# A change to a kernel

A Trainium2 kernel in raw Bass. Each change is traced through the code before it is run; then its result is given, and at the end why.

## The inputs

From the reference program:

~~~python
D_MODEL = 1024
BATCH = 1
SEQ = 512
DEPTH = 2
CHUNK = 64
SB_BLOCK = 128
EPS = 1e-6
GLA_HEADS = 4
GLA_HEAD_K = 64
GLA_HEAD_V = 128
GLA_DK = GLA_HEADS * GLA_HEAD_K
GLA_DV = GLA_HEADS * GLA_HEAD_V
GLA_GATE_RANK = 16
GLA_GATE_NORMALIZER = 16.0
SB_HEADS = 8
SB_HEAD_DIM = 64
SB_D = SB_HEADS * SB_HEAD_DIM
MIX_WIDTH = GLA_DV + SB_D
IN_WIDTH = 2 * GLA_DK + 2 * GLA_DV + GLA_GATE_RANK + 3 * SB_D
CONV_WIDTH = 31
D_FF = -(-8 * D_MODEL // (3 * 256)) * 256
N_EVEN = (DEPTH + 1) // 2
N_ODD = DEPTH // 2
N_MIXERS = 2
HEAD_DIM = 64
V_DIM = 2 * HEAD_DIM
N_HEADS = D_MODEL // V_DIM
QK_WIDTH = N_HEADS * 2 * HEAD_DIM
V_WIDTH = N_HEADS * V_DIM
ROT_DIM = HEAD_DIM // 4
ROPE_THETA = 500000.0
Q_BLOCK = 128
CONV_WIDTH_2 = 3
CONV_DIM = D_MODEL
D_FF_2 = 4 * D_MODEL
N_ATTN = (DEPTH + 1) // 2
N_CONV = DEPTH // 2
_drawn_inputs = setup_inputs
def setup_inputs(seed=0):
    out = dict(first_inputs(seed))
    for name, value in second_inputs(seed + 1).items():
        if name != "x":
            out[name + "_2"] = value
    return out
def setup_inputs(seed=0):
    import zlib
    import numpy as np
    out = dict(_drawn_inputs(seed))
    spreads = {}
    factors = {'hy_sb_q_norm': 4.013,
     'hy_sb_k_norm': 4.421,
     'attn_lambda_q2_2': 7.912,
     'attn_lambda_k2_2': 6.676,
     'attn_subln_g_2': 4.758,
     'norm_mixer_post_2': 3.661,
     'norm_mlp_pre_2': 3.684,
     'norm_mlp_post_2': 3.978,
     'attn_lambda_q1_2': 64.0,
     'attn_lambda_k1_2': 8.0}
    for name, (base, spread) in spreads.items():
        noise = np.random.default_rng([zlib.crc32(name.encode()), seed]).standard_normal(out[name].shape)
        drawn = base * np.exp(spread * noise) if base else spread * noise
        out[name] = __import__('jax').numpy.asarray(drawn.astype(out[name].dtype))
    for name, factor in factors.items():
        out[name] = (out[name] * factor).astype(out[name].dtype)
    return out
~~~

## The kernel

This version passes the check below. Parts that the changes do not touch are left out, as marked.

~~~python
from contextlib import ExitStack
import numpy as np
import concourse.bass as bass
from concourse import mybir
F32 = mybir.dt.float32
F32R = mybir.dt.float32r
ACT = mybir.ActivationFunctionType
ALU = mybir.AluOpType
AX = mybir.AxisListType
P = 128
T = 512
D = 1024
KB = D // P
TB = T // P
# ... lines 15 to 17 left out
RING = 4
PART = D // 2
WARM = 5
AHEAD = 2
TAPS = 31
SHIFTS = 4
GROUPS = (5, 5, 5, 5, 5, 5, 6, 7)
TAP_GROUPS = max(GROUPS)
TAPS_PE = SHIFTS * TAP_GROUPS
# ... lines 27 to 32 stand in the diff
PIVOT = 2
CENTERED = 5
FF_GROUPS = (8, 8, 6)
MLP_GROUPS = 4
SB_HEADS, DA_HEADS, GLA_HEADS = 8, 8, 4
SB_PAIRS = SB_HEADS // 2
# ... lines 39 to 41 left out
T_GV, T_GR, T_SV, T_SB, T_WO = 4, 8, 12, 16, 24
# ... lines 43 to 51 left out
T_SC = T_MLP0 + 64
# ... lines 53 to 78 left out
DO_ENDS = [q for q, (n, k) in enumerate(DO_UNITS) if k == KB - 1 or k == EARLY - 1 and n < KB - 1]
class Tile:
    def __init__(self, n, rounds=0):
        self.n, self.rounds = n, rounds
        self.slot = n % RING
    def plus(self, d):
        return Tile(self.n + d, self.rounds)
    @property
    def count(self):
        return self.rounds * RING + (self.n + 1)
    @property
    def loaded(self):
        return self.rounds * 16 + 16 * (self.n // RING + 1)
def build(nc, x_t, stream, w_glr, w_gate, vecs, consts, taps, out_t):
    with ExitStack() as ctx:
# ... lines 94 to 97 left out
        ps = ctx.enter_context(nc.psum_tensor("ps", [P, 8, 512], F32))
        flat = ps[:].rearrange("p b c -> p (b c)")
        h = sb("h", [P, KB, T])
        xh, xl = sb("xh", [P, KB, T], F32R), sb("xl", [P, KB, T], F32R)
# ... lines 102 to 104 left out
        yh, yl = sb("yh", [P, KB, T], F32R), sb("yl", [P, KB, T], F32R)
        raw = sb("raw", [P, RING, D])
        whi, wlo = sb("whi", [P, RING, D], F32R), sb("wlo", [P, RING, D], F32R)
# ... lines 108 to 113 left out
        rrow = sb("rrow", [P, T])
        lncol = sb("lncol", [P, TB])
        rcol = sb("rcol", [P, TB])
        nlam = sb("nlam", [P, 1])
        lamt = sb("lamt", [P, 2, 2])
        def cst(name, rows=slice(None), cols=None):
            a, n = _consts[name]
            return const[rows, a:a + (cols or n)]
# ... lines 122 to 129 left out
        def arena(**shapes):
            scope = ExitStack()
            with scope:
                return {k: scope.enter_context(nc.sbuf_tensor(k, [P] + list(v[:-1] if v[-1] is F32R else v),
                                                              F32R if v[-1] is F32R else F32))
                        for k, v in shapes.items()}
        A = {}
# ... lines 137 to 144 stand in the diff
                           sl=(2, 1280), sp=(2, 1280), spl=(2, 1280, F32R)))
            A.update(arena(_sraw=(2, T), _ssq=(2, T), _srr=(2, T), _sqn=(2, T), _vp=(TB, P), _pad2=(256,),
                           sph=(2, 1280, F32R)))
        A.update(arena(tg=(2, T), ts=(2, T), tu=(2, T), th=(2, T)))
        A.update(arena(t3=(2, T), ub=(2, T + PAD), u4=(3, SHIFTS, COPY), cv=(KB, T), mu=(T,), s1=(T,)))
        A.update(arena(dv=(TB, D), draw=(2, T), dsh=(2, T), dq=(2, 2, T), vh=(2, TB, P), ex=(2, 2, T),
                       da=(2, T), aT=(1280,), dot=(T,), nm=(2, 2), sm=(2, 2), rc=(2, 2),
                       r1=(2, 1)))
        A.update(arena(m=(KB, T), mr=(2, T), mh=(2, T), cb=(2, T), cc=(2, T), cx=(2, T), uc=(2, T + 2),
                       cy=(2, T)))
        loaded = [sem(f"weight_loaded{s}") for s in range(RING)]
        whi_ready = sem("whi_ready")
        wlo_ready = sem("wlo_ready")
        tile_done = sem("tile_done")
        evac_done = sem("evac_done")
        x_in = [sem(f"x_in{k}") for k in range(KB)]
        small_in = [sem(f"small_in{k}") for k in range(4)]
        part_in = [sem(f"part_in{j}") for j in range(RING)]
        xh_ready, x_ready = sem("xh_ready"), sem("x_ready")
# ... lines 164 to 167 left out
        ln_ready, rrow_ready, rcol_ready = sem("ln_ready"), sem("rrow_ready"), sem("rcol_ready")
        lncol_ready = sem("lncol_ready")
        h_added = sem("h_added")
        h_added_pool = sem("h_added_pool")
        h_summed = sem("h_summed")
        h_added_act = sem("h_added_act")
        post_t = sem("post_t")
        stored = sem("stored")
        S = {}
        def s(name):
# ... lines 178 to 184 stand in the diff
                  "sb_o sb_yh sb_yl "
                  "taps_in u4_in0 u4_in1 u4_in2 pw_t1 pw_t2 pw_sg pw_u pw_zero u4_act u4_pool cv_pe cv_chain cv_done piv_sum piv_mm piv_ready cen_ready cen_sq "
                  "ln_s1 ln_acc mean_mm mean_neg mean_sq ln_var cen_again ln_t ln_s "
                  "lam_p lam_s lam_e lam_ready "
                  "da_sh da_shs da_rc da_qn da_vh da_s da_max da_exp da_rcp da_r1 da_t da_a da_T da_aT da_o da_sq da_sum "
                  "da_ln da_rr da_ot do_part do_sum sc_u sc_y sc_zero").split():
# ... lines 191 to 201 left out
        ACC, at = {}, 0
# ... lines 203 to 213 left out
        def _(sp):
            for name in CREDITED:
                sp.sem_inc(s(name), CREDIT)
            pre = slice(_cols["pre"], _cols["pre"] + 64)
            sp.dma_start(vec[:, pre], vecs[:, pre]).then_inc(small_in[0], 16)
            def x_block(k):
                sp.dma_start(h[:, k], x_t[k * P:(k + 1) * P, :]).then_inc(x_in[k], 16)
            def first_part(k):
                j, c = k // 2, slice(k % 2 * PART, k % 2 * PART + PART)
                sp.dma_start(raw[:, j, c], stream[j, :, c]).then_inc(loaded[j] if k % 2 else part_in[j], 16)
# ... lines 224 to 233 stand in the diff
                sp.dma_start(raw[:, j], stream[bass.ds(r * RING + j, 1)].rearrange("a p c -> (a p) c"))\
                  .then_inc(loaded[j], 16)
            def spread(b):
                arrived = s(f"u4_in{b % 3}")
                sp.wait_ge(s("pw_u"), b + 1)
                if b >= 3:
                    sp.wait_ge(s("cv_pe"), 4 * (b - 2))
                for d in range(SHIFTS):
                    for i in range(4):
                        if b == KB - 1 and 4 * d + i >= LAST_SP:
                            continue
                        sp.dma_start(A["u4"][32 * d:32 * d + 32, b % 3, i], A["ub"][32 * i:32 * i + 32, b % 2, d:d + COPY])\
# ... lines 246 to 249 left out
            sp.wait_ge(tile_done, T_PW1)
# ... lines 251 to 263 left out
            for k in range(KB):
                if k in LAST_PE:
                    sp.wait_ge(h_added_act, LAST_PE.index(k) + 1)
                elif k in LAST_DVE:
                    sp.wait_ge(h_added, 8 * 3 + LAST_DVE.index(k) + 1)
                else:
                    sp.wait_ge(h_added_pool, LAST_POOL.index(k) + 1)
                sp.dma_start(out_t[k * P:(k + 1) * P, :], h[:, k]).then_inc(stored, 16)
            sp.wait_ge(stored, 16 * KB)
        @block.scalar
        def _(act):
            def split_hi(t):
                if t.n + RING >= NT:
                    return
                a = t.plus(RING)
                act.wait_ge(loaded[a.slot], a.loaded)
                act.wait_ge(tile_done, t.count)
                act.activation(whi[:, a.slot], raw[:, a.slot], ACT.Copy).then_inc(whi_ready, 1)
# ... lines 282 to 288 left out
            def pre_block(name, k):
                act.activation(xh[:, k], h[:, k], ACT.Copy, scale=col("pre", 8 * PRE[name] + k)).then_inc(xh_ready, 1)
                square_block(name, k, h[:, k])
            def inv_rms(name, n, preload=True, bank=4, out=None):
                if preload:
                    act.preload_act_table_set(LN_EXP)
                act.wait_ge(sum_ready, SUM[name] + 1)
                if SUM[name]:
                    act.wait_ge(rrow_ready, SUM[name])
                act.activation(lnb[:], ps[:, bank], ACT.Ln, scale=1.0 / n, bias=EPS).then_inc(ln_ready, 1)
                act.wait_ge(ln_ready, SUM[name] + 1)
                act.activation(rrow[:] if out is None else out, lnb[:], ACT.Exp, scale=-0.5).then_inc(rrow_ready, 1)
            def inv_rms_col(n, bank=5):
                act.wait_ge(colsum_ready, n)
                act.activation(lncol[:], ps[:, bank, 0:TB], ACT.Ln, scale=1.0 / D, bias=EPS).then_inc(lncol_ready, 1)
                act.wait_ge(lncol_ready, n)
                act.activation(rcol[:], lncol[:], ACT.Exp, scale=-0.5).then_inc(rcol_ready, 1)
            def down_tile(t, k, name):
                if name:
                    act.wait_ge(evac_done, t.count)
                    act.activation(xh[:, k], h[:, k], ACT.Copy, scale=col("pre", 8 * PRE[name] + k)).then_inc(xh_ready, 1)
                    split_hi(t)
                    square_block(name, k, h[:, k])
                else:
                    split_hi(t)
            def post_stage(which, name):
                for k in range(KB):
                    act.wait_ge(h_added, 8 * POST[which] + k + 1)
                    pre_block(name, k)
            act.preload_act_table_set(LN_EXP)
            def x_hi(k):
# ... lines 320 to 358 stand in the diff
                act.activation(A["sr"][:, j], A["sr"][:, j], ACT.Silu).then_inc(s("silu_r"), 1)
                split_hi(Tile(T_GR + j))
            for n in range(T_SV, T_SV + 2):
                split_hi(Tile(n))
            for hh in range(GLA_HEADS):
                act.wait_ge(s("go_ready"), hh + 1)
                if hh >= 2:
                    act.wait_ge(s("gsum_ready"), hh - 1)
                act.activation(A["gt"][:, (hh % 2) * T:(hh % 2 + 1) * T], ps[:, 4 + hh], ACT.Square)\
                   .then_inc(s("gsq_ready"), 1)
                if hh < 2:
                    split_hi(Tile(T_SV + 2 + hh))
            def gla_rms(hh):
# ... lines 372 to 374 left out
                act.activation(lnb[:], ps[:, 2 + hh % 2], ACT.Ln, scale=1.0 / P, bias=EPS).then_inc(s("gln_ready"), 1)
                act.wait_ge(s("gln_ready"), hh + 1)
                act.activation(A["S"][:, 2 * hh:2 * hh + 2].rearrange("p a j v -> p (a j v)"), lnb[:], ACT.Exp,
                               scale=-0.5).then_inc(s("grr_ready"), 1)
# ... lines 379 to 382 left out
            def rms_qk(p, c):
# ... lines 384 to 388 left out
                act.activation(lnb[:], ps[:, c], ACT.Ln, scale=1.0 / 64, bias=EPS).then_inc(s("sb_ln"), 1)
# ... lines 390 to 392 left out
                act.activation(A["srr"][:, c], lnb[:], ACT.Exp, scale=-0.5,
                               bias=float(-np.log(8.0)) if c == 0 else 0.0).then_inc(s("sb_rr"), 1)
            def soft_exp(p, hh):
                n, b = 2 * p + hh, 2 + 3 * hh
                act.wait_ge(s("sb_z"), n + 1)
                act.activation(A["sl"][:, hh], flat[:, b * 512:b * 512 + 1280], ACT.Abs).then_inc(s("sb_abs"), 1)
                act.wait_ge(s("sb_abs"), n + 1)
                act.activation(A["sl"][:, hh], A["sl"][:, hh], ACT.Exp, scale=-1.0).then_inc(s("sb_exp"), 1)
# ... lines 401 to 403 left out
            def soft_hi(p, hh):
                act.wait_ge(s("sb_sp"), 2 * p + hh + 1)
                act.activation(A["sph"][:, hh], A["sp"][:, hh], ACT.Copy).then_inc(s("sb_sph"), 1)
            def weights(p, hh):
                n, b = 2 * p + hh, 2 + 3 * hh
                act.wait_ge(s("sb_acc"), n + 1)
                act.activation(A["sl"][:, hh], flat[:, b * 512:b * 512 + 1280], ACT.Exp).then_inc(s("sb_w"), 1)
            def out_hi(p, hh):
                b, r = 0 if p < SB_PAIRS - 1 else 2 + 3 * hh, slice(64 * hh, 64 * hh + 64)
                act.wait_ge(s("sb_o"), 2 * p + hh + 1)
                act.activation(yh[r, 4 + p], ps[r, b], ACT.Copy).then_inc(s("sb_yh"), 1)
# ... lines 415 to 425 left out
            for hh in range(GLA_HEADS):
                act.wait_ge(s("gy_ready"), hh + 1)
                act.activation(yh[:, hh], A["gv"][:, hh], ACT.Copy).then_inc(yh_ready, 1)
# ... lines 429 to 453 left out
            def swiglu(f, t0, following):
                name = f"ff{f}"
                inv_rms(name, D)
                def up(g, i):
                    for u in (0, 1):
# ... lines 459 to 464 left out
                        act.activation(block_of(yh, i * 2 + u), A["th"][:, u],
                                       ACT.Copy).then_inc(yh_ready, 1)
# ... lines 467 to 499 left out
            for n in range(LAST_SP, LAST_SP + LAST_ACT):
                for d, i in (divmod(n, 4),):
                    act.activation(A["u4"][32 * d:32 * d + 32, (KB - 1) % 3, i],
                                   A["ub"][32 * i:32 * i + 32, (KB - 1) % 2, d:d + COPY], ACT.Copy).then_inc(s("u4_act"), 1)
# ... lines 504 to 508 left out
            act.activation(A["t3"][:, 1], ps[:, 7], ACT.Square, scale=1.0 / D).then_inc(s("mean_sq"), 1)
            act.wait_ge(s("ln_var"), 1)
            act.wait_ge(rrow_ready, SUM["lnvar"])
            act.activation(lnb[:], A["t3"][:, 0], ACT.Ln, bias=EPS).then_inc(ln_ready, 1)
            act.wait_ge(ln_ready, SUM["lnvar"] + 1)
            act.activation(rrow[:], lnb[:], ACT.Exp, scale=-0.5).then_inc(rrow_ready, 1)
            for k in range(KB):
# ... lines 516 to 521 left out
                act.activation(yh[:, k], A["u4"][:, 1, k % 2, 0:T], ACT.Copy).then_inc(yh_ready, 1)
# ... lines 523 to 526 left out
            for j in range(3):
                if j == 2:
                    act.wait_ge(s("lam_s"), 1)
                    act.activation(lamt[:, 1], ps[:, 2, 0:2], ACT.Exp).then_inc(s("lam_e"), 1)
# ... lines 531 to 535 left out
            def head_pair(i, before, fill):
# ... lines 537 to 543 left out
                def copy_T(e, u):
                    n, kv, at = 4 * e + u, (u + 1) * P, P * u * (u + 1) // 2
                    act.wait_ge(s("da_T"), i * 8 + (n + 1))
                    act.activation(A["aT"][:, at:at + kv], ps[:, 6, 0:kv], ACT.Copy).then_inc(s("da_aT"), 1)
# ... lines 548 to 550 left out
                def out_rms(done):
                    act.wait_ge(s("da_sum"), done)
                    act.activation(lnb[:], ps[:, 6], ACT.Ln, scale=1.0 / P, bias=EPS).then_inc(s("da_ln"), 1)
                    act.wait_ge(s("da_ln"), done + CREDIT)
                    act.activation(lnb[:], lnb[:], ACT.Exp, scale=-0.5).then_inc(s("da_rr"), 1)
# ... lines 556 to 639 left out
            def short_conv(i, done=0):
                for u in range(4):
# ... lines 642 to 645 left out
                    act.activation(block_of(yh, i * 4 + u), A["cy"][:, u % 2],
                                   ACT.Copy).then_inc(yh_ready, 1)
# ... lines 648 to 653 left out
            for n, k in enumerate(LAST_PE):
                act.wait_ge(h_summed, n + 1)
                act.activation(h[:, k], ps[:, LAST_BANK[k]], ACT.Copy).then_inc(h_added_act, 1)
        @block.vector
        def _(dve):
            def split_lo(t):
                if t.n + RING >= NT:
                    return
                a = t.plus(RING)
                dve.wait_ge(whi_ready, a.count)
                dve.tensor_tensor(wlo[:, a.slot], raw[:, a.slot], whi[:, a.slot].bitcast(F32), ALU.subtract)\
                   .then_inc(wlo_ready, 1)
            def pre_lo(name, k):
                dve.wait_ge(xh_ready, 8 * PRE[name] + k + 1)
                dve.scalar_tensor_tensor(xl[:, k], h[:, k], col("pre", 8 * PRE[name] + k), xh[:, k].bitcast(F32),
                                         ALU.mult, ALU.subtract).then_inc(x_ready, 1)
            def scaled(dst, t, bank):
                dve.wait_ge(tile_done, t.count)
                dve.tensor_tensor(dst, ps[:, bank], rrow[:], ALU.mult).then_inc(evac_done, 1)
# ... lines 673 to 696 left out
            def last_norm():
                a = 8 * POST["mlp1"]
                dve.wait_ge(rrow_ready, SUM["mlp1_post"] + 1)
                for k in range(KB):
                    t = ps[:, 6] if k in LAST_DVE else A["m"][:, k]
                    dve.scalar_tensor_tensor(t, A["m"][:, k], col("post", a + k), ps[:, 5], ALU.mult,
                                             ALU.mult).then_inc(post_t, 1)
                    if k in LAST_DVE:
# ... lines 705 to 723 stand in the diff
                    sq_sum("hyb", k - 1)
            sq_sum("hyb", KB - 1)
# ... lines 726 to 756 stand in the diff
            for j in range(4):
                scaled(A["sr"][:, j], Tile(T_GR + j), j)
                split_lo(Tile(T_GR + j))
            dve.wait_ge(s("dec_ready"), 1)
            for n in range(8):
                if n % 2 == 0:
# ... lines 763 to 767 left out
                        dve.tensor_copy(A["S"][:, n, j], upd).then_inc(s("state_ready"), 1)
                    else:
                        dve.wait_ge(s("state_ready"), 2 * (n - 1) + j + 1)
                        dve.scalar_tensor_tensor(A["S"][:, n, j], A["S"][:, n - 1, j], A["dec"][:, j, n:n + 1], upd,
                                                 ALU.mult, ALU.add).then_inc(s("state_ready"), 1)
# ... lines 773 to 775 left out
            for t in (2, 3, 0, 1):
                dve.tensor_scalar(A["sv"][:, t], ps[:, t], rcol[:, t:t + 1], None, ALU.mult).then_inc(evac_done, 1)
            split_lo(Tile(T_SB - 1))
            def gla_out(hh):
                dve.wait_ge(s("grr_ready"), hh + 1)
                dve.scalar_tensor_tensor(A["gv"][:, hh], ps[:, 4 + hh], col("gla"),
                                         A["S"][:, 2 * hh:2 * hh + 2].rearrange("p a j v -> p (a j v)"), ALU.mult,
                                         ALU.mult).then_inc(s("gt_ready"), 1)
                dve.wait_ge(s("gt_ready"), hh + 1)
                dve.wait_ge(s("silu_r"), 4)
                dve.tensor_tensor(A["gv"][:, hh], A["gv"][:, hh], A["sr"][:, hh], ALU.mult).then_inc(s("gy_ready"), 1)
# ... lines 787 to 797 left out
                dve.scalar_tensor_tensor(A["sp"][:, hh], flat[:, b * 512:b * 512 + 1280], 0.0, A["sl"][:, hh],
                                         ALU.max, ALU.add).then_inc(s("sb_sp"), 1)
            def soft_lo(p, hh):
                dve.wait_ge(s("sb_sph"), 2 * p + hh + 1)
                dve.tensor_tensor(A["spl"][:, hh], A["sp"][:, hh], A["sph"][:, hh].bitcast(F32), ALU.subtract)\
                   .then_inc(s("sb_spl"), 1)
# ... lines 804 to 818 left out
            for hh in range(GLA_HEADS):
                dve.wait_ge(yh_ready, hh + 1)
                dve.wait_ge(s("gy_ready"), hh + 1)
                dve.tensor_tensor(yl[:, hh], A["gv"][:, hh], yh[:, hh].bitcast(F32), ALU.subtract).then_inc(y_ready, 1)
# ... lines 823 to 895 left out
            def take_value(b):
                t = Tile(T_PW1 + 2 * b)
                dve.wait_ge(tile_done, t.count)
                dve.tensor_tensor(ps[:, t.slot], ps[:, t.slot], rrow[:], ALU.mult).then_inc(s("pw_t1"), 1)
                split_lo(t)
            def take_gate(b):
                t = Tile(T_PW1 + 2 * b + 1)
                dve.wait_ge(tile_done, t.count)
                dve.tensor_tensor(ps[:, t.slot], ps[:, t.slot], rrow[:], ALU.mult).then_inc(s("pw_t2"), 1)
# ... lines 905 to 1008 left out
            dve.tensor_scalar(A["mu"][:], ps[:, 7], -1.0 / D, None, ALU.mult).then_inc(s("mean_neg"), 1)
# ... lines 1010 to 1052 left out
            def rope(c, t, done, split=True):
# ... lines 1054 to 1062 left out
                dve.tensor_tensor(A["dsh"][:, c], A["dsh"][:, c], cst("sin"), ALU.mult).then_inc(s("da_shs"), 1)
# ... lines 1064 to 1167 left out
            def mlp(f, t0):
# ... lines 1169 to 1173 left out
                def up(g, i, ahead=0):
                    for j in range(4):
# ... lines 1176 to 1185 left out
                        dve.tensor_tensor(block_of(yl, i * 4 + j), A["mh"][:, j % 2],
                                          block_of(yh, i * 4 + j).bitcast(F32), ALU.subtract).then_inc(y_ready, 1)
# ... lines 1188 to 1209 left out
            def short_conv(i, ahead=0):
                for u in range(4):
                    tc, tx, tb = (Tile(T_SC + 3 * u + c, i * 3) for c in range(3))
# ... lines 1213 to 1232 left out
                    dve.wait_ge(evac_done, tb.count)
# ... lines 1234 to 1248 left out
        def _(pool):
# ... lines 1250 to 1278 left out
            def rotated(pair, e, c):
# ... lines 1280 to 1283 left out
                pool.tensor_tensor(A["dq"][:, e, c], A["draw"][:, c], cst("cos"), ALU.mult).then_inc(s("da_rc"), 1)
# ... lines 1285 to 1302 left out
        def _(pe):
            def passes(out, t_hi, t_lo, a_hi, a_lo, first, last, stationary_is_weight=True):
                w = ((t_hi, a_hi), (t_hi, a_lo), (t_lo, a_hi))
                for n, (wt, ac) in enumerate(w):
                    lhs, rhs = (wt, ac) if stationary_is_weight else (ac, wt)
                    mm = pe.matmul(out, lhs, rhs, start=first and n == 0, stop=last and n == 2)
                return mm
            def tile(t, bank, hi, lo, ready=None, base=0, blocks=KB, free=None):
                pe.wait_ge(wlo_ready, t.count)
                if free is None:
                    if t.n >= RING:
                        pe.wait_ge(evac_done, t.count - RING)
                else:
                    pe.wait_ge(evac_done, free)
                w_h = whi[:, t.slot].rearrange("p (k n) -> p k n", k=KB)
                w_l = wlo[:, t.slot].rearrange("p (k n) -> p k n", k=KB)
                for k in range(blocks):
                    if ready is not None:
                        pe.wait_ge(ready, base + (k + 1))
                    mm = passes(ps[:, bank], w_h[:, k], w_l[:, k], hi[:, k], lo[:, k], k == 0, k == blocks - 1)
                mm.then_inc(tile_done, 1)
            def part(t, bank, hi, lo, blocks, free=None, ready=None, base=0):
                if blocks[0] == 0:
                    pe.wait_ge(wlo_ready, t.count)
                    if free is not None:
                        pe.wait_ge(evac_done, free)
                w_h = whi[:, t.slot].rearrange("p (k n) -> p k n", k=KB)
                w_l = wlo[:, t.slot].rearrange("p (k n) -> p k n", k=KB)
                for k in blocks:
                    if ready is not None:
                        pe.wait_ge(ready, base + (k + 1))
                    mm = passes(ps[:, bank], w_h[:, k], w_l[:, k], hi[:, k], lo[:, k], k == 0, k == KB - 1)
                if blocks[-1] == KB - 1:
                    mm.then_inc(tile_done, 1)
            def wide(t, j, rows, cols, bank=0, free=None):
                pe.wait_ge(wlo_ready, t.count)
# ... lines 1339 to 1345 stand in the diff
                        kk = j * rows + k
                        mm = passes(ps[:, bank + tb, 0:cols], w_h[:, k], w_l[:, k], xh[:, kk, tok], xl[:, kk, tok],
                                    kk == 0, kk == KB - 1, stationary_is_weight=False)
                mm.then_inc(tile_done, 1)
            def row_sum(name, bank=4):
                if name in BY_PE:
                    pe.wait_ge(acc_ready, ACC[name] + KB - 1)
                    pe.matmul(ps[:, bank], cst("ones"), acc[:], start=True, stop=False)
                    pe.wait_ge(sq_ready, (SUM[name] - (SUM[name] > 3) + 1) * KB)
                    mm = pe.matmul(ps[:, bank], cst("ones"), sq[:, 1], start=False, stop=True)
                else:
                    pe.wait_ge(acc_ready, ACC[name] + ADDS[name])
                    mm = pe.matmul(ps[:, bank], cst("ones"), acc[:], start=True, stop=True)
                mm.then_inc(sum_ready, 1)
            def col_sum(name, bank=5):
                last_by_pe = name in BY_PE
                pe.wait_ge(acc_ready, ACC[name] + (KB - 1 if last_by_pe else ADDS[name]))
                if last_by_pe:
                    pe.wait_ge(sq_ready, (SUM[name] - (SUM[name] > 3) + 1) * KB)
                for tb in range(TB):
                    tok = slice(tb * P, (tb + 1) * P)
                    mm = pe.matmul(ps[:, bank, tb:tb + 1], acc[:, tok], cst("ones", cols=1), start=True,
                                   stop=not last_by_pe)
                    if last_by_pe:
                        mm = pe.matmul(ps[:, bank, tb:tb + 1], sq[:, 1, tok], cst("ones", cols=1), start=False, stop=True)
                mm.then_inc(colsum_ready, 1)
# ... lines 1372 to 1374 left out
            def first_round(t0, tiles, hi, lo, hi_ready, ready, base, name=None, tail=0):
                if name:
                    keep_clock(15)
                pe.wait_ge(wlo_ready, t0.plus(tiles - 1).count)
                pe.wait_ge(evac_done, t0.count - 1)
                w_h = [whi[:, j].rearrange("p (k n) -> p k n", k=KB) for j in range(tiles)]
                w_l = [wlo[:, j].rearrange("p (k n) -> p k n", k=KB) for j in range(tiles)]
# ... lines 1382 to 1386 left out
                for j in range(tiles):
                    pe.matmul(ps[:, j], w_h[j][:, 0], lo[:, 0], start=False, stop=False)
                for k in range(1, KB - 1 - tail):
                    pe.wait_ge(ready, base + (k + 1))
                    for j in range(tiles):
                        passes(ps[:, j], w_h[j][:, k], w_l[j][:, k], hi[:, k], lo[:, k], False, False)
                for j in range(tiles):
                    for k in range(KB - 1 - tail, KB):
                        if j == 0:
                            pe.wait_ge(ready, base + (k + 1))
                        mm = passes(ps[:, j], w_h[j][:, k], w_l[j][:, k], hi[:, k], lo[:, k], False, k == KB - 1)
# ... lines 1398 to 1427 stand in the diff
            for n in range(WARM):
# ... lines 1429 to 1467 stand in the diff
            for tb in range(TB):
                for c in range(2):
                    tok = slice(64 * c, 64 * c + 64)
                    for j in range(2):
                        u = 2 * tb + j
                        for e in range(2):
                            hd = 2 * j + e
                            mm = pe.matmul(ps[64 * e:64 * e + 64, 4 + 2 * c + u // 4, (u % 4) * P:(u % 4 + 1) * P],
                                           A["gk"][tok, tb, hd * 64:hd * 64 + 64], A["gv"][tok, tb, hd * P:(hd + 1) * P],
# ... lines 1477 to 1482 left out
            for j in range(2):
                for n in range(8):
                    tok = slice(n * 64, n * 64 + 64)
# ... lines 1486 to 1507 left out
            def qk_sum(p, c):
                pe.wait_ge(s("sb_sq"), 2 * p + c + 1)
                pe.matmul(ps[:, c], cst("blk64"), A["ssq"][:, c], start=True, stop=True).then_inc(s("sb_sum"), 1)
            def scores(p):
# ... lines 1512 to 1514 left out
                else:
                    pe.wait_ge(s("gt_ready"), GLA_HEADS)
                    pe.wait_ge(s("gln_ready"), GLA_HEADS)
                    pe.wait_ge(s("exact_ready"), 1)
# ... lines 1519 to 1524 left out
                for hh in (0, 1):
                    for kb in range(TB):
                        a = (2 + 3 * hh) * 512 + start_of[kb]
                        mm = pe.matmul(flat[:, a:a + P], cst_r("ident"), cst_r("neg_sb"), start=False, stop=True,
                                       skip_group_check=True)
                    mm.then_inc(s("sb_z"), 1)
            def accumulate(p, hh):
                b = 2 + 3 * hh
                pe.wait_ge(s("sb_spl"), 2 * p + hh + 1)
                for kb in range(TB):
                    a = b * 512 + start_of[kb]
                    for k2 in range(kb, TB):
                        off, w2 = (k2 - kb) * P, 512 - k2 * P
                        for part_of_sp in (A["sph"][:, hh], A["spl"][:, hh]):
                            mm = pe.matmul(flat[:, a + off:a + off + w2], cst_r("negtri" if k2 == kb else "negones"),
                                      part_of_sp[:, start_of[k2]:start_of[k2] + w2], start=False, stop=True,
                                      skip_group_check=True)
# ... lines 1542 to 1636 left out
            for n in range(1, 2 * KB):
                tile(Tile(T_PW1 + n), n % RING, xh, xl)
                if n == 9:
                    pe.wait_ge(s("piv_sum"), 1)
                    pe.matmul(ps[:, 7], cst("ones"), A["s1"][:], start=True, stop=True).then_inc(s("piv_mm"), 1)
# ... lines 1642 to 1651 left out
            pe.matmul(ps[:, 7], cst("ones"), A["cv"][:, KB - 1], start=False, stop=True).then_inc(s("mean_mm"), 1)
            pe.wait_ge(s("cen_sq"), KB)
            pe.matmul(ps[:, 4], cst("ones"), sq[:, (KB - 1) % 2], start=False, stop=True).then_inc(sum_ready, 1)
# ... lines 1655 to 1660 left out
            for j in range(4):
                if j == 2:
                    pe.wait_ge(evac_done, T_DV)
                    pe.wait_ge(s("lam_p"), 1)
                    pe.matmul(ps[:, 2, 0:2], cst("ones"), lamt[:, 0], start=True, stop=True).then_inc(s("lam_s"), 1)
# ... lines 1666 to 1668 left out
                pe.wait_ge(x_ready, 8 * PRE["da"] + 2 * j + 2)
# ... lines 1670 to 1675 left out
            def out_units(q0, q1):
                for q in range(q0, q1):
                    t, (n, k) = Tile(T_DO + q // 8), DO_UNITS[q]
                    late = q >= LATE
                    bank = (2, 3, 0, 1)[n % 4] if late else n % 2
                    if q % 8 == 0:
                        pe.wait_ge(wlo_ready, t.count)
# ... lines 1683 to 1695 left out
                    last = q in DO_ENDS
# ... lines 1697 to 1701 left out
            def head_pair(i, before, fill):
# ... lines 1703 to 1740 left out
                def norm_sum(done):
                    pe.wait_ge(s("da_sq"), done)
                    pe.matmul(ps[:, 6], cst("ones"), sq[:, 0], start=True, stop=True).then_inc(s("da_sum"), 1)
# ... lines 1744 to 1806 left out
            def result(k):
                pe.wait_ge(post_t, 8 * POST["mlp1"] + k + 1)
                pe.matmul(ps[:, LAST_BANK[k]], cst("ident"), A["m"][:, k], start=False, stop=True).then_inc(h_summed, 1)
# ... lines 1810 to 1819 left out
def _narrow(w, k0, n):
    rows = w[k0:k0 + D, n * P:(n + 1) * P]
    if rows.shape[0] < D:
        rows = np.concatenate([rows, np.zeros((D - rows.shape[0], P), rows.dtype)])
    return rows.reshape(KB, P, P).transpose(1, 0, 2).reshape(P, D)
# ... lines 1825 to 1834 left out
    tiles = [np.concatenate(parts[4 * j:4 * j + 4], axis=1) for j in range(RING)]
# ... lines 1836 to 1842 left out
        out, at = [], 0
# ... lines 1844 to 1878 left out
    def put(name, v, at=0):
# ... lines 1880 to 1909 left out
def _constants():
# ... lines 1911 to 1913 left out
        at, n = _consts[name]
# ... lines 1915 to 1926 left out
    inv = 500000.0 ** (-np.arange(0, 16, 2, dtype=np.float32) / np.float32(16))
    ang = (np.arange(T, dtype=np.float32)[:, None] * inv[None, :].astype(np.float32)).astype(np.float32)
    cos, sin = np.ones((64, T), np.float32), np.zeros((64, T), np.float32)
    cos[:half] = cos[half:16] = np.cos(ang).T
    sin[:half], sin[half:16] = -np.sin(ang).T, np.sin(ang).T
    put("cos", np.tile(cos, (2, 1)))
    put("sin", np.tile(sin, (2, 1)))
    return f
def kernel(**inputs):
    import concourse.bacc as bacc
# ... lines 1937 to 1948 stand in the diff
    }
    nc = bacc.Bacc("TRN2", target_bir_lowering=False, num_devices=1)
    args = [nc.dram_tensor(n, v.shape, mybir.dt.from_np(v.dtype), kind="ExternalInput").ap() for n, v in arrays.items()]
    out_t = nc.dram_tensor("out_t", (D, T), F32, kind="ExternalOutput").ap()
    build(nc, *args, out_t)
    got = run_bass_kernel_spmd(nc, [arrays], core_ids=[0]).results[0]["out_t"]
    return np.ascontiguousarray(np.asarray(got).T)[None]
~~~

## The check

Each version is built for the chip and then run in the instruction-level simulator with its race detector on. The run must end, and the outputs must be finite and agree with the reference within bounds. A version can fail by a data race, a semaphore race, a deadlock, NaN or inf, wrong values, a read of memory that it has not written, or a refusal by the build. The simulator fills memory that was never written with NaN and refuses most reads of bytes that still belong to an earlier tile.

## Change 1, to the kernel above

~~~diff
--- before.py
+++ after.py
@@ -27,6 +27,8 @@
 OWN = tuple(TAPS - SHIFTS * g for g in GROUPS)
 OWN_AT = tuple(sum(OWN[:b]) for b in range(len(OWN) + 1))
 PAD = TAPS - 1
+RANK = 16
+KEYS = 256
 COPY = T + SHIFTS * (TAP_GROUPS - 1)
 TAPW = SHIFTS * TAP_GROUPS * 32
 LAST_SP, LAST_ACT = 6, 7
@@ -137,8 +139,8 @@
         hyb = ExitStack()
         with hyb:
             A["sv"] = sb("sv", [P, TB, T], F32, hyb)
-            A.update(arena(glr=(T,), wg2=(256,), la=(TB, 256), gk=(TB, 256), gq=(2, T), wgl=(D, F32R),
-                           gv=(TB, T), sr=(4, T), gt=(D,), dec=(2, 8), wgr=(D,), wgh=(D, F32R)))
+            A.update(arena(glr=(P,), glt=(P,), _p0=(256,), wg2=(256,), la=(TB, 256), gk=(TB, 256), gq=(2, T), wgr=(KB * RANK,),
+                           _p1=(D - KB * RANK,), gv=(TB, T), sr=(4, T), gt=(D,), dec=(2, 8)))
             A.update(arena(_glr=(T,), _wg2=(256,), _la=(TB, 256), _gk=(TB, 256), _gq=(2, T), _wgl=(D,),
                            _gv=(TB, T), _sr=(4, T), _gt=(D,), _dec=(2, 8), S=(8, 2, P)))
             A.update(arena(sraw=(2, T), ssq=(2, T), srr=(2, T), sqn=(2, T), vp=(TB, P), _pad=(256,),
@@ -178,7 +180,7 @@
             if name not in S:
                 S[name] = sem(name)
             return S[name]
-        for n in ("exact_ready sb_sph sb_spl wglr_in wglr_hi wglr_lo glr_done glr_evac warm warm_done first_hi first_lo gq_done gate_x gate_abs gate_exp gate_ln la_ready suf_ready "
+        for n in ("exact_ready sb_sph sb_spl wglr_in wglr_hi wglr_lo q_hi q_lo glt_ready glr_done glr_evac warm warm_done first_hi first_lo gq_done gate_x gate_abs gate_exp gate_ln la_ready suf_ready "
                   "kd_ready kend_ready dec_ready upd_ready state_ready go_ready gsq_ready gsum_ready "
                   "gln_ready grr_ready gt_ready gy_ready silu_r "
                   "sb_sq sb_sum sb_ln sb_rr sb_qn sb_vp sb_z sb_abs sb_exp sb_ln2 sb_sp sb_acc sb_w "
@@ -224,10 +226,10 @@
             for k in range(KB):
                 x_block(k)
                 first_part(k)
-                if k == 3:
+                if k == 0:
                     sp.dma_start(A["wgr"][:], w_glr).then_inc(s("wglr_in"), 16)
             sp.dma_start(const[:], consts).then_inc(small_in[1], 16)
-            sp.dma_start(A["wg2"][0:17, :], w_gate).then_inc(small_in[2], 16)
+            sp.dma_start(A["wg2"][:], w_gate).then_inc(small_in[2], 16)
             sp.dma_start(vec[:, 64:], vecs[:, 64:]).then_inc(small_in[3], 16)
             def load(r, j):
                 sp.wait_ge(wlo_ready, r * RING + (j + 1 - RING))
@@ -320,39 +322,43 @@
                 act.wait_ge(x_in[k], 16)
                 act.activation(xh[:, k], h[:, k], ACT.Copy, scale=col("pre", k)).then_inc(xh_ready, 1)
             def first_hi(k):
-                j, c = k // 2, slice(k % 2 * PART, k % 2 * PART + PART)
+                j, c = k // 2, slice(k % 2 * PART + KEYS, k % 2 * PART + PART)
                 act.wait_ge(loaded[j] if k % 2 else part_in[j], 16)
-                act.activation(whi[:, j, c], raw[:, j, c], ACT.Copy).then_inc(whi_ready if k % 2 else s("first_hi"), 1)
+                act.activation(whi[:, j, c], raw[:, j, c], ACT.Copy).then_inc(s("q_hi"), 1)
+                act.activation(yh[:, k, 0:KEYS], raw[:, j, c.start - KEYS:c.start], ACT.Copy)\
+                   .then_inc(whi_ready if k % 2 else s("first_hi"), 1)
             act.wait_ge(small_in[0], 16)
             for k in range(KB):
                 x_hi(k)
                 first_hi(k)
-                if k == 3:
+                if k == 0:
                     act.wait_ge(s("wglr_in"), 16)
-                    act.activation(A["wgh"][:], A["wgr"][:], ACT.Copy).then_inc(s("wglr_hi"), 1)
+                    act.activation(yh[:, :, KEYS:KEYS + RANK], A["wgr"][:].rearrange("p (k n) -> p k n", k=KB), ACT.Copy)\
+                       .then_inc(s("wglr_hi"), 1)
                 if k:
                     square_block("hyb", k - 1, h[:, k - 1])
             square_block("hyb", KB - 1, h[:, KB - 1])
             split_hi(Tile(0))
             split_hi(Tile(1))
-            inv_rms("hyb", D, preload=False)
-            inv_rms_col(1)
+            inv_rms("hyb", D, preload=False, bank=6)
+            inv_rms_col(1, bank=7)
             split_hi(Tile(2))
             act.wait_ge(small_in[1], 16)
             act.activation(exact[:], const[:, 0:NEXACT], ACT.Copy).then_inc(s("exact_ready"), 1)
             split_hi(Tile(3))
             act.wait_ge(small_in[3], 16)
+            split_hi(Tile(T_GV))
             act.wait_ge(s("gate_x"), 1)
-            act.activation(A["gt"][:], flat[:, 6 * 512:8 * 512], ACT.Abs).then_inc(s("gate_abs"), 1)
+            act.activation(A["gt"][:].rearrange("p (t k) -> p t k", t=TB), ps[:, 0:TB, 0:KEYS], ACT.Abs).then_inc(s("gate_abs"), 1)
             act.wait_ge(s("gate_abs"), 1)
             act.activation(A["gt"][:], A["gt"][:], ACT.Exp, scale=-1.0).then_inc(s("gate_exp"), 1)
             act.wait_ge(s("gate_exp"), 1)
             act.activation(A["gt"][:], A["gt"][:], ACT.Ln, bias=1.0).then_inc(s("gate_ln"), 1)
-            for n in range(T_GV, T_GR):
+            for n in range(T_GV + 1, T_GR):
                 split_hi(Tile(n))
             act.wait_ge(s("suf_ready"), 1)
-            act.activation(A["gt"][:], flat[:, 4 * 512:6 * 512], ACT.Exp, scale=1.0 / 16).then_inc(s("kd_ready"), 1)
-            act.activation(A["dec"][:], ps[:, 6, 0:16].rearrange("p (j n) -> p j n", j=2), ACT.Exp,
+            act.activation(A["gt"][:], flat[:, 2 * 512:4 * 512], ACT.Exp, scale=1.0 / 16).then_inc(s("kd_ready"), 1)
+            act.activation(A["dec"][:], ps[:, 1, 0:16].rearrange("p (j n) -> p j n", j=2), ACT.Exp,
                            scale=1.0 / 16).then_inc(s("dec_ready"), 1)
             for j in range(4):
                 act.wait_ge(evac_done, T_GR + j + 1)
@@ -705,19 +711,22 @@
                         dve.wait_ge(post_t, a + k + 1)
                         dve.tensor_tensor(h[:, k], t, h[:, k], ALU.add).then_inc(h_added, 1)
             dve.memset(acc[:], 0.0).then_inc(s("warm"), 1)
-            dve.memset(A["glr"][0:32, :], 1.0).then_inc(s("glr_evac"), 1)
+            dve.memset(A["glt"][:], 1.0).then_inc(s("glt_ready"), 1)
             def first_lo(k):
-                j, c = k // 2, slice(k % 2 * PART, k % 2 * PART + PART)
+                j, c = k // 2, slice(k % 2 * PART + KEYS, k % 2 * PART + PART)
+                dve.wait_ge(s("q_hi"), k + 1)
+                dve.tensor_tensor(wlo[:, j, c], raw[:, j, c], whi[:, j, c].bitcast(F32), ALU.subtract)\
+                   .then_inc(s("q_lo"), 1)
                 dve.wait_ge(whi_ready if k % 2 else s("first_hi"), j + 1)
-                dve.tensor_tensor(wlo[:, j, c], raw[:, j, c], whi[:, j, c].bitcast(F32), ALU.subtract)\
-                   .then_inc(wlo_ready if k % 2 else s("first_lo"), 1)
+                dve.tensor_tensor(yl[:, k, 0:KEYS], raw[:, j, c.start - KEYS:c.start], yh[:, k, 0:KEYS].bitcast(F32),
+                                  ALU.subtract).then_inc(wlo_ready if k % 2 else s("first_lo"), 1)
             for k in range(KB):
                 pre_lo("hyb", k)
                 first_lo(k)
-                if k == 3:
+                if k == 0:
                     dve.wait_ge(s("wglr_hi"), 1)
-                    dve.tensor_tensor(A["wgl"][:], A["wgr"][:], A["wgh"][:].bitcast(F32), ALU.subtract)\
-                       .then_inc(s("wglr_lo"), 1)
+                    dve.tensor_tensor(yl[:, :, KEYS:KEYS + RANK], A["wgr"][:].rearrange("p (k n) -> p k n", k=KB),
+                                      yh[:, :, KEYS:KEYS + RANK].bitcast(F32), ALU.subtract).then_inc(s("wglr_lo"), 1)
                 if k == 2:
                     dve.wait_ge(s("warm_done"), 1)
                 if k >= 2:
@@ -726,31 +735,35 @@
             split_lo(Tile(0))
             split_lo(Tile(1))
             dve.wait_ge(rrow_ready, 1)
-            dve.wait_ge(s("glr_done"), 1)
-            dve.wait_ge(s("glr_evac"), 1)
-            dve.tensor_tensor(A["glr"][0:16, :], ps[0:16, 6], rrow[0:16, :], ALU.mult).then_inc(s("glr_evac"), 1)
-            split_lo(Tile(2))
             dve.wait_ge(s("gq_done"), 1)
             for j in range(2):
-                dve.scalar_tensor_tensor(A["gq"][:, j], ps[:, 2 + j], 64 ** -0.5, rrow[:], ALU.mult, ALU.mult)\
+                dve.scalar_tensor_tensor(A["gq"][:, j], ps[:, 4 + j], 64 ** -0.5, rrow[:], ALU.mult, ALU.mult)\
                    .then_inc(evac_done, 1)
             dve.wait_ge(rcol_ready, 1)
             dve.wait_ge(tile_done, T_GV)
+            dve.wait_ge(s("glt_ready"), 1)
             for t in range(TB):
-                last = dve.tensor_scalar(A["gk"][:, t], ps[:, t // 2, (t % 2) * 256:(t % 2 + 1) * 256],
-                                         rcol[:, t:t + 1], None, ALU.mult)
+                last = dve.tensor_scalar(A["glt"][:, 32 * t:32 * t + RANK], ps[:, t, KEYS:KEYS + RANK], rcol[:, t:t + 1],
+                                         None, ALU.mult)
+            last.then_inc(s("glt_ready"), 1)
+            for t in range(TB):
+                last = dve.tensor_scalar(A["gk"][:, t], ps[:, t, 0:KEYS], rcol[:, t:t + 1], None, ALU.mult)
                 if t % 2:
                     last.then_inc(evac_done, 1)
+            split_lo(Tile(2))
             split_lo(Tile(3))
+            dve.wait_ge(s("glr_done"), 1)
+            dve.tensor_copy(A["glr"][:], ps[:, 2, 0:P]).then_inc(s("glr_evac"), 1)
+            split_lo(Tile(T_GV))
             dve.wait_ge(small_in[3], 16)
             dve.wait_ge(s("gate_ln"), 1)
-            dve.scalar_tensor_tensor(A["la"][:].rearrange("p t k -> p (t k)"), flat[:, 6 * 512:8 * 512], 0.0,
-                                     A["gt"][:], ALU.min, ALU.subtract).then_inc(s("la_ready"), 1)
-            for n in range(T_GV, T_GR):
+            dve.scalar_tensor_tensor(A["la"][:], ps[:, 0:TB, 0:KEYS], 0.0,
+                                     A["gt"][:].rearrange("p (t k) -> p t k", t=TB), ALU.min, ALU.subtract).then_inc(s("la_ready"), 1)
+            for n in range(T_GV + 1, T_GR):
                 split_lo(Tile(n))
             dve.wait_ge(tile_done, T_GR)
             for t in range(TB):
-                dve.tensor_scalar(A["gv"][:, t], ps[:, t], rcol[:, t:t + 1], None, ALU.mult).then_inc(evac_done, 1)
+                dve.tensor_scalar(A["gv"][:, t], ps[:, 4 + t], rcol[:, t:t + 1], None, ALU.mult).then_inc(evac_done, 1)
             dve.wait_ge(s("kd_ready"), 1)
             gkf = A["gk"][:].rearrange("p t k -> p (t k)")
             dve.tensor_tensor(gkf, gkf, A["gt"][:], ALU.mult).then_inc(s("kend_ready"), 1)
@@ -1339,7 +1352,7 @@
                 w_h = whi[:, t.slot].rearrange("p (k n) -> p k n", k=rows)
                 w_l = wlo[:, t.slot].rearrange("p (k n) -> p k n", k=rows)
                 for tb in range(TB) if free is None else (2, 3, 0, 1):
-                    if free is not None:
+                    if free is not None and free[tb]:
                         pe.wait_ge(evac_done, free[tb])
                     tok = slice(tb * P, (tb + 1) * P)
                     for k in range(rows):
@@ -1398,30 +1411,18 @@
                     mm.then_inc(tile_done, 1)
                     if name and j == 1:
                         row_sum(name)
-            g_h = A["wgh"][:].rearrange("p (k n) -> p k n", k=KB)
-            g_l = A["wgl"][:].rearrange("p (k n) -> p k n", k=KB)
-            def gate_rank(k):
-                mm = passes(ps[:, 6], g_h[:, k], g_l[:, k], xh[:, k], xl[:, k], k == 0, k == KB - 1)
-                if k == KB - 1:
-                    mm.then_inc(s("glr_done"), 1)
-            def part_ready(k):
-                pe.wait_ge(wlo_ready if k % 2 else s("first_lo"), k // 2 + 1)
-                pe.wait_ge(x_ready, k + 1)
             def gla_q(k):
                 for j in range(2):
                     c = slice(k % 2 * PART + 256 + j * P, k % 2 * PART + 256 + j * P + P)
-                    mm = passes(ps[:, 2 + j], whi[:, k // 2, c], wlo[:, k // 2, c], xh[:, k], xl[:, k], k == 0, k == KB - 1)
+                    mm = passes(ps[:, 4 + j], whi[:, k // 2, c], wlo[:, k // 2, c], xh[:, k], xl[:, k], k == 0, k == KB - 1)
                 if k == KB - 1:
                     mm.then_inc(s("gq_done"), 1)
             def gla_k(k):
-                c = slice(k % 2 * PART, k % 2 * PART + 256)
-                w_h, w_l = whi[:, k // 2, c], wlo[:, k // 2, c]
+                w_h, w_l = yh[:, k, 0:KEYS + RANK], yl[:, k, 0:KEYS + RANK]
                 for tb in range(TB):
                     tok = slice(tb * P, (tb + 1) * P)
-                    out = ps[:, tb // 2, (tb % 2) * 256:(tb % 2 + 1) * 256]
-                    for n, (ac, wt) in enumerate(((xh, w_h), (xl, w_h), (xh, w_l))):
-                        mm = pe.matmul(out, ac[:, k, tok], wt, start=k == 0 and n == 0 and tb % 2 == 0,
-                                       stop=k == KB - 1 and n == 2, skip_group_check=True)
+                    mm = passes(ps[:, tb, 0:KEYS + RANK], w_h, w_l, xh[:, k, tok], xl[:, k, tok], k == 0, k == KB - 1,
+                                stationary_is_weight=False)
                 if k % 2:
                     mm.then_inc(tile_done, 1)
             pe.wait_ge(s("warm"), 1)
@@ -1429,39 +1430,47 @@
                 mm = pe.matmul(ps[:, 7, 0:256], acc[:, 0:P], acc[:, 0:256], start=True, stop=True)
             mm.then_inc(s("warm_done"), 1)
             for k in range(KB):
-                part_ready(k)
-                if k == 4:
-                    pe.wait_ge(s("wglr_lo"), 1)
-                    for k0 in range(4):
-                        gate_rank(k0)
-                if k >= 4:
-                    gate_rank(k)
+                pe.wait_ge(s("q_lo"), k + 1)
+                pe.wait_ge(x_ready, k + 1)
                 if k == 6:
                     pe.wait_ge(small_in[1], 16)
-                    row_sum("hyb")
-                    col_sum("hyb")
+                    row_sum("hyb", bank=6)
+                    col_sum("hyb", bank=7)
                 gla_q(k)
+                pe.wait_ge(wlo_ready if k % 2 else s("first_lo"), k // 2 + 1)
+                if k == 0:
+                    pe.wait_ge(s("wglr_lo"), 1)
                 gla_k(k)
-            pe.wait_ge(s("glr_evac"), 2)
+            pe.wait_ge(ln_ready, 1)
+            pe.wait_ge(lncol_ready, 1)
+            wide(Tile(T_GV), 0, 2, 512, bank=4, free=(1, 2, None, None))
+            pe.wait_ge(s("glt_ready"), 2)
+            pe.wait_ge(evac_done, T_GV)
+            pe.transpose(ps[:, 2, 0:P], A["glt"][:], cst("ident")).then_inc(s("glr_done"), 1)
+            wide(Tile(T_GV + 1), 1, 2, 512, bank=4)
+            pe.wait_ge(s("glr_evac"), 1)
             pe.wait_ge(small_in[2], 16)
             for tb in range(TB):
-                mm = pe.matmul(ps[:, 6 + tb // 2, (tb % 2) * 256:(tb % 2 + 1) * 256], A["glr"][0:17, tb * P:(tb + 1) * P],
-                               A["wg2"][0:17, :], start=True, stop=True)
+                r = slice(32 * tb, 32 * tb + RANK + 1)
+                mm = pe.matmul(ps[:, tb, 0:KEYS], A["glr"][r, :], A["wg2"][r, :],
+                               start=True, stop=True)
             mm.then_inc(s("gate_x"), 1)
-            for j in range(4):
-                wide(Tile(T_GV + j), j, 2, 512, free=(3, 4, 1, 2) if j == 0 else None)
+            for j in range(2, 4):
+                wide(Tile(T_GV + j), j, 2, 512, bank=4)
             pe.wait_ge(s("la_ready"), 1)
             pe.wait_ge(rcol_ready, 1)
             pe.wait_ge(rrow_ready, 1)
             for tb in range(TB):
-                pe.matmul(ps[:, 4 + tb // 2, (tb % 2) * 256:(tb % 2 + 1) * 256], cst("later64"), A["la"][:, tb],
+                pe.matmul(ps[:, 2 + tb // 2, (tb % 2) * 256:(tb % 2 + 1) * 256], cst("later64"), A["la"][:, tb],
                           start=True, stop=True)
             for j in range(2):
                 for tb in range(TB):
-                    mm = pe.matmul(ps[:, 6, j * 8 + 2 * tb:j * 8 + 2 * tb + 2], A["la"][:, tb, j * P:(j + 1) * P],
+                    mm = pe.matmul(ps[:, 1, j * 8 + 2 * tb:j * 8 + 2 * tb + 2], A["la"][:, tb, j * P:(j + 1) * P],
                                    cst("chunk"), start=True, stop=True)
             mm.then_inc(s("suf_ready"), 1)
             for j in range(4):
+                if j == 1:
+                    pe.wait_ge(s("dec_ready"), 1)
                 tile(Tile(T_GR + j), j, xh, xl)
             pe.wait_ge(s("kend_ready"), 1)
             pe.wait_ge(s("dec_ready"), 1)
@@ -1937,12 +1946,12 @@
     from concourse.bass_utils import run_bass_kernel_spmd
     a = {k: np.asarray(v) for k, v in inputs.items()}
     w_in = a["hy_w_in"][0]
-    glr = np.concatenate([w_in[:, 1536:1552], np.zeros((D, P - 16), w_in.dtype)], axis=1)
+    gate = np.concatenate([a["hy_w_gate2"][0], a["hy_b_gate"], np.zeros((32 - RANK - 1, KEYS), w_in.dtype)], axis=0)
     arrays = {
         "x_t": np.ascontiguousarray(a["x"][0].T),
         "stream": _stream(a),
-        "w_glr": np.ascontiguousarray(_narrow(glr, 0, 0)),
-        "w_gate": np.ascontiguousarray(np.concatenate([a["hy_w_gate2"][0], a["hy_b_gate"]], axis=0)),
+        "w_glr": np.ascontiguousarray(w_in[:, 1536:1536 + RANK].reshape(KB, P, RANK).transpose(1, 0, 2).reshape(P, -1)),
+        "w_gate": np.ascontiguousarray(np.tile(gate, (TB, 1))),
         "vecs": _vectors(a),
         "consts": _constants(),
         "taps": _taps(a),
~~~

### Trace

1. The hunks, in order.
 - Constants: `RANK = 16` and `KEYS = 256`.
 - Arena: `glr` becomes (P,), and `glt`, `_p0`, `_p1` are added. `wgl`, `wgh` and the old `wgr` go; a 128-column `wgr` takes the start of `wgl`'s place.
 - Semaphores: `q_hi`, `q_lo`, `glt_ready` are added.
 - SP: `wgr` is loaded at k=0, and `wg2` is loaded over 128 partitions.
 - ACT: `first_hi` is split between `whi` and `yh`. The gate weights go to `yh[:, :, 256:272]`. The norms read banks 6 and 7, `split_hi(Tile(T_GV))` comes earlier, and the gate, `kd` and `dec` reads change banks.
 - DVE: the matching low parts go to `yl`. `glt` gets a memset and scaled columns, and `glr` a copy of its transpose. gq comes from banks 4-5, gk from 0-3, gv from 4-7.
 - PE `wide`: `free[tb]` may be None.
 - PE: `gate_rank` goes, `gla_k` is 272 columns wide, a transpose is added, gate matmuls run per 32-row group, and suffix and chunk sums move to banks 2-3 and 1.
 - Host: `w_glr` and `w_gate` are repacked.

2. Arena. Old layout: glr 512, then wg2, la, gk, gq, wgl 1024. New: 128+128+256=512, then the same, then wgr 8*16=128 plus `_p1` 896=1024. So `gv` onward keep the offsets of the `_glr`...`_dec` mirror, and `S` now overlays nothing live. SBUF does not grow here. Three semaphores are added.

3. Host data. `w_glr` is (1024,16) → (8,128,16) → (128,8,16) → (128,128), matching `"p (k n) -> p k n"` with k=8. `gate` stacks 16 + 1 + (32-16-1=15) = 32 rows, tiled by 4 to (128,256), which fills `wg2[:]`. Rows 32t..32t+16 hold the weights and bias.

4. First round, k=0. ACT writes `whi[:,0,256:512]` (q_hi=1) and `yh[:,0,0:256]` (first_hi=1), then after `wglr_in` all eight gate slices (wglr_hi=1). DVE waits q_hi 1 and gives q_lo 1, waits first_hi 1 and gives first_lo 1, then gives wglr_lo. PE waits q_lo 1, x_ready 1, runs `gla_q(0)`, then waits first_lo 1 and wglr_lo 1. Every byte of `yh/yl[:,0,0:272]` has a writer before its read.
 At k=5, j=2: DVE's `q_hi` wait is 6 and `whi_ready` 3; PE waits wlo_ready 3. At k=7, whi_ready and wlo_ready reach 4, as `Tile.count` needs.

5. Could raw slot 0 be reloaded too early? `load(1,0)` waits wlo_ready 1, given by the last DVE read of slot 0 (k=1). The ACT reads were awaited by DVE through q_hi, first_hi and whi_ready. DVE is strict FIFO by the Trainium skill's PSUM page, so earlier reads come first. `split_hi(Tile(0))` waits tile_done 1, put on `gla_k(1)`, after both `gla_q` reads of slot 0; the skill says matmuls complete in program order. Closed.

6. `yh`/`yl` as staging: the next writers are `yh[:, hh]` after gy_ready and `yh[r, 4+p]` after sb_o. Both lie behind tile_done 4, which DVE awaits before gk. Closed.

7. PSUM in round one. Each `gla_k` output is 272 fp32 = 1088 bytes in its own bank 0-3, with start at k=0 only; gq has banks 4 and 5. Row sum is in 6 and column sums in 7. The warm matmuls use bank 7 on PE only, earlier. The k==6 sums wait for DVE and ACT work on blocks 6 and 7, which waits on no later PE work. No cycle.

8. `wide(Tile(T_GV), ..., bank=4, free=(1,2,None,None))` visits tb 2,3,0,1, thus banks 6,7,4,5. Is bank 6 free without a wait inside? `pe.wait_ge(ln_ready, 1)` follows ACT's Ln of bank 6, and `lncol_ready` that of bank 7. Banks 4 and 5 wait evac_done 1 and 2, the two gq reads. wlo_ready 5 comes from `split_lo(Tile(0))`. Closed.

9. The gate path. The DVE memset gives glt_ready 1, and DVE awaits it before writing columns 32t..32t+15. Column 32t+16 stays 1.0. The last write gives glt_ready 2. gk then brings evac_done to 4.
 PE waits both, then transposes fp32 into bank 2; all gk reads of banks 0-3 have finished. `ident` arrived by the small_in[1] wait at k==6. DVE copies the result to `glr` after glr_done. Row 32t+r is then rank r of token block t, and row 32t+16 is the ones row for the bias.

10. Are the four gate matmuls legal? Rows 32t..32t+16 start at 0, 32, 64, 96 on both operands, the starts the TensorE page allows, K=17 fits 32 rows, and output has 128 partitions from 0. The PSUM page warns that different row tiles may not write one bank together; here each `tb` has its own bank. How the builder picks tile rows at 96 is not printed; that leaves a small doubt.

11. Does anything wait in a circle? ACT's `split_hi(T_GV)` needs tile_done 5, which is `wide` j=0; that needs evac 2, which needs rrow_ready, issued earlier on ACT. DVE's `split_lo(2)` and `split_lo(3)` need whi_ready 7 and 8, from ACT on tile_done 3 and 4. `wide` j=1 needs wlo_ready 6, already given. DVE's `split_lo(T_GV)` needs whi_ready 9, given before ACT's gate_x wait. gate_x needs glr_evac 1, given before that `split_lo`. gate_ln then leads to la_ready, and `wide` j=2,3 need only wlo_ready 7, 8. Closed.

12. After the gate: Abs and the la read take `ps[:, 0:4, 0:256]`, one PSUM input on DVE, and la_ready orders suffix writes in banks 2-3 and chunk sums in bank 1. Suffix halves are contiguous for `flat[:, 1024:2048]`, in tb order as `gk` needs.

13. The R tiles write banks 0-3 while evac waits 5..8 now count reads of banks 4-7. Who frees 0-3? Bank 0: la_ready. Bank 1: the new `dec_ready` wait at j==1. Banks 2 and 3 were read by the `kd` Exp, just before the `dec` Exp on ACT, a strict FIFO, so dec_ready comes after it. DVE issues gv before it waits kd_ready, so evac counts arrive. The wait at j=3 for evac 8 also covers state updates into banks 4-7.

14. evac_done totals: gq 2, gk 2, gv 4, so 8 before the R tiles, and ACT's `T_GR + j + 1` still fits. `.bitcast(F32)` on the strided `yh` slice keeps the element size.

15. No fault follows. The riskiest new access is the R tiles' reuse of banks 1-3, closed by `pe.wait_ge(s("dec_ready"), 1)` at j==1. The remaining doubt is the builder's handling of the operand at partition 96. The forecast is a pass.

Verdict before the run: it passes the check (chance of passing: 84 in 100).

### Result

The version passed the check.

## Why change 1 passed

A near version failed with a data race:

~~~text
PsumBankConflict: PSUM bank conflict (core 0): PE WRITE(ps) and the earlier PE WRITE(ps) both use PSUM bank 0, partitions 0-31, and nothing orders them: the earlier instruction is PE instruction #204 and engine PE is only synchronized with PE instructions through #179. PSUM collision: two Tensor Engine matmuls from different row tiles (stationary operands at SBUF partitions 0 and 64, tiling mode 32x128) write the same PSUM bank quadrant (partitions 0-127 and 0-127) without ordering. The PE array runs different row tiles of one tiling mode concurrently; on trn2 this is NRT error 1004 (PSUM_COLLISION) at 4 or more fp32 columns per matmul and silently wrong sums at 1-2 columns.
[cut]
~~~

From that version to this one:

~~~diff
--- before.py
+++ after.py
@@ -350,5 +350,5 @@
             split_hi(Tile(T_GV))
             act.wait_ge(s("gate_x"), 1)
-            act.activation(A["gt"][:], flat[:, 0:2 * 512], ACT.Abs).then_inc(s("gate_abs"), 1)
+            act.activation(A["gt"][:].rearrange("p (t k) -> p t k", t=TB), ps[:, 0:TB, 0:KEYS], ACT.Abs).then_inc(s("gate_abs"), 1)
             act.wait_ge(s("gate_abs"), 1)
             act.activation(A["gt"][:], A["gt"][:], ACT.Exp, scale=-1.0).then_inc(s("gate_exp"), 1)
@@ -758,6 +758,6 @@
             dve.wait_ge(small_in[3], 16)
             dve.wait_ge(s("gate_ln"), 1)
-            dve.scalar_tensor_tensor(A["la"][:].rearrange("p t k -> p (t k)"), flat[:, 0:2 * 512], 0.0,
-                                     A["gt"][:], ALU.min, ALU.subtract).then_inc(s("la_ready"), 1)
+            dve.scalar_tensor_tensor(A["la"][:], ps[:, 0:TB, 0:KEYS], 0.0,
+                                     A["gt"][:].rearrange("p (t k) -> p t k", t=TB), ALU.min, ALU.subtract).then_inc(s("la_ready"), 1)
             for n in range(T_GV + 1, T_GR):
                 split_lo(Tile(n))
@@ -1453,5 +1453,5 @@
             for tb in range(TB):
                 r = slice(32 * tb, 32 * tb + RANK + 1)
-                mm = pe.matmul(ps[:, tb % 2, (tb // 2) * 256:(tb // 2 + 1) * 256], A["glr"][r, :], A["wg2"][r, :],
+                mm = pe.matmul(ps[:, tb, 0:KEYS], A["glr"][r, :], A["wg2"][r, :],
                                start=True, stop=True)
             mm.then_inc(s("gate_x"), 1)
~~~

The riskiest place is the four gate matmuls. `r = slice(32 * tb, 32 * tb + RANK + 1)` starts the stationary rows at 0, 32, 64 and 96, so the four matmuls are different row tiles, and the loop puts no wait between them. The output `ps[:, tb, 0:KEYS]` gives each its own bank, 0 to 3, so running them together is harmless.

The near version wrote `ps[:, tb % 2, (tb // 2) * 256:(tb // 2 + 1) * 256]`. There tb 0 and 2 share bank 0, with columns 0-255 and 256-511, and tb 1 and 3 share bank 1. Its message names bank 0 and rows 0 and 64, which are tb 0 and tb 2. Disjoint columns did not help, and neither did issue order on PE: PE was synchronized with its own instructions only through #179, and the earlier write is #204.

The rule stands in the message and in the Trainium skill's PSUM page: different row tiles may not write one bank at the same time, and software must order them. On trn2 the message gives NRT error 1004 for matmuls this wide; no chip run is shown.

The new reads `ps[:, 0:TB, 0:KEYS]` follow the same bank-per-block layout.

The trace in hindsight. Step 10 decided it: it cited the warning that different row tiles may not write one bank together, and closed it with each `tb` having its own bank. That is the very fault of the near version.



The doubt in step 10, operands starting at partition 96, is settled for the build and simulator by the pass. Step 11's absence of a circle, step 13's reuse of banks 0-3 and step 9's ordering of the transpose are confirmed by the same run. Step 6 rested partly on left-out lines, since other writers of `yh` are not all printed; the pass agrees with it. Behaviour on a chip: not run.

To carry over. When a change splits small-K matmuls over operand rows starting at 0, 32, 64 and 96, list the PSUM bank of each output: matmuls from different row tiles of one tiling mode that write the same quadrant, with no wait or explicit drain between them, need different banks, and disjoint columns of one bank are not enough.
